# A change to a kernel

A Trainium2 kernel in raw Bass. Each change is traced through the code before it is run; then its result is given, and at the end why.

## The inputs

From the reference program:

~~~python
D_MODEL = 1024
BATCH = 1
SEQ = 1024
DEPTH = 1
CTX_LEN = 256
GRID_W = 64
D_MIX = D_MODEL
MLSTM_HEADS = 4
MLSTM_HEAD_DIM = D_MODEL // 8
D_MLSTM = MLSTM_HEADS * MLSTM_HEAD_DIM
FOURIER_GROUPS = 8
FOURIER_GROUP_DIM = (D_MIX - D_MLSTM) // FOURIER_GROUPS
D_FOURIER = FOURIER_GROUPS * FOURIER_GROUP_DIM
N_DIRS = 2
N_GATE_COLS = N_DIRS * 2 * MLSTM_HEADS
D_IN_PROJ = 4 * D_MLSTM + N_GATE_COLS + D_FOURIER
SPLITS = (2 * D_MLSTM, 3 * D_MLSTM, 4 * D_MLSTM, 4 * D_MLSTM + N_GATE_COLS)
CHUNK = 128
CONV_K = 3
N_EXPERTS = 64
TOP_K = 8
D_EXPERT = D_MODEL // 4
ROUTED_SCALE = 2.5
EXPERT_BLOCK = 128
DEEPNORM_ALPHA = (2.0 * DEPTH) ** 0.25
DEEPNORM_BETA = (8.0 * DEPTH) ** -0.25
LN_EPS = 1e-5
kernel_name = "hybrid_mlstm_fourier_moe_diffusion_block"
_drawn_inputs = setup_inputs
def setup_inputs(seed: int = 0) -> dict:
    key = jax.random.key(seed)
    ks = jax.random.split(key, 24)
    def nrm(k, shape, scale):
        return scale * jax.random.normal(k, shape, jnp.float32)
    f_bias = jnp.linspace(3.0, 6.0, MLSTM_HEADS, dtype=jnp.float32)
    gate_b = jnp.stack([nrm(ks[9], (DEPTH, N_DIRS, MLSTM_HEADS), 0.1),
                        f_bias + nrm(ks[10], (DEPTH, N_DIRS, MLSTM_HEADS), 0.1)], axis=2)
    return {
        "x": nrm(ks[0], (BATCH, SEQ, D_MODEL), 1.0),
        "c": nrm(ks[1], (BATCH, D_MODEL), 1.0),
        "ctx": nrm(ks[2], (BATCH, CTX_LEN, D_MODEL), 1.0),
        "c_ctx": nrm(ks[3], (D_MODEL,), 1.0),
        "w_ada": nrm(ks[4], (DEPTH, D_MODEL, 6 * D_MODEL), 0.5 * D_MODEL ** -0.5),
        "b_ada": nrm(ks[5], (DEPTH, 6 * D_MODEL), 0.02),
        "w_in": nrm(ks[6], (DEPTH, D_MODEL, D_IN_PROJ), D_MODEL ** -0.5),
        "conv_w": nrm(ks[7], (DEPTH, CONV_K, CONV_K, 2 * D_MLSTM), 1.0 / CONV_K),
        "conv_b": nrm(ks[8], (DEPTH, 2 * D_MLSTM), 0.02),
        "gate_b": gate_b,
        "head_g": 1.0 + nrm(ks[11], (DEPTH, D_MLSTM), 0.02),
        "w_out": nrm(ks[12], (DEPTH, D_MIX, D_MODEL), DEEPNORM_BETA * D_MIX ** -0.5),
        "ln1_g": 1.0 + nrm(ks[13], (DEPTH, D_MODEL), 0.02),
        "ln1_b": nrm(ks[14], (DEPTH, D_MODEL), 0.02),
        "w_router": nrm(ks[15], (DEPTH, D_MODEL, N_EXPERTS), D_MODEL ** -0.5),
        "router_bias": nrm(ks[16], (DEPTH, N_EXPERTS), 0.01),
        "w_expert_gu": nrm(ks[17], (DEPTH, N_EXPERTS, D_MODEL, 2 * D_EXPERT), D_MODEL ** -0.5),
        "w_expert_down": nrm(ks[18], (DEPTH, N_EXPERTS, D_EXPERT, D_MODEL), DEEPNORM_BETA * D_EXPERT ** -0.5),
        "w_shared_gu": nrm(ks[19], (DEPTH, D_MODEL, 2 * D_EXPERT), D_MODEL ** -0.5),
        "w_shared_down": nrm(ks[20], (DEPTH, D_EXPERT, D_MODEL), DEEPNORM_BETA * D_EXPERT ** -0.5),
        "ln2_g": 1.0 + nrm(ks[21], (DEPTH, D_MODEL), 0.02),
        "ln2_b": nrm(ks[22], (DEPTH, D_MODEL), 0.02),
    }
def setup_inputs(seed=0):
    import zlib
    import numpy as np
    out = dict(_drawn_inputs(seed))
    spreads = {}
    factors = {'ctx': 7.257,
     'c_ctx': 5.605,
     'conv_b': 8.0,
     'head_g': 33.219,
     'ln2_g': 7.511,
     'ln2_b': 7.771}
    for name, (base, spread) in spreads.items():
        noise = np.random.default_rng([zlib.crc32(name.encode()), seed]).standard_normal(out[name].shape)
        drawn = base * np.exp(spread * noise) if base else spread * noise
        out[name] = __import__('jax').numpy.asarray(drawn.astype(out[name].dtype))
    for name, factor in factors.items():
        out[name] = (out[name] * factor).astype(out[name].dtype)
    return out
~~~

## The kernel

This version passes the check below. Parts that the changes do not touch are left out, as marked.

~~~python
from contextlib import ExitStack
import numpy as np
import concourse.bass as bass
from concourse import mybir
P = 128
D = 1024
KT = D // P
SEQ = 1024
CTX = 256
NTC = CTX // P
NTX = SEQ // P
NT = NTC + NTX
# ... lines 13 to 19 left out
DE = 256
# ... lines 21 to 23 left out
WE = KT * 2 * DE + (DE // P) * D
# ... lines 25 to 82 left out
def build(nc, a, out):
    ctx = ExitStack()
    with ctx:
# ... lines 86 to 93 left out
        A0, B0, C0, D0 = 0, 10240, 19496, 40000
        arena_base = (nc.sbuf_base + 31) // 32 * 32
        arena = sb("arena", ARENA)
        def at(o, n):
            return arena[:, o:o + n]
# ... lines 99 to 129 left out
        def overlay(name, o, cols, dt):
            return nc.alloc_sbuf_tensor_at(name, [P, cols], dt, offset=arena_base + 4 * o)
# ... lines 132 to 135 left out
        def bank(i):
            return psum[:, 512 * i:512 * i + 512]
        ada = [at(C0, 8192).rearrange("p (k n) -> p k n", k=8), at(C0 + 8192, 8192).rearrange("p (k n) -> p k n", k=8)]
        piece = [at(D0, 4096).rearrange("p (k n) -> p k n", k=4), at(D0 + 4096, 4096).rearrange("p (k n) -> p k n", k=4)]
        xin = [at(B0 + 1024 * t, 1024) for t in range(9)] + [at(D0 + 4096, 1024)]
# ... lines 141 to 189 left out
        tT = at(C0 + 8192, 8192).rearrange("p (k n) -> p k n", k=8)
# ... lines 191 to 209 left out
        onehot = overlay("onehot", C0, NOH * 2 * TOPK * P, mybir.dt.float16)[:, :].rearrange("p (b v k n) -> p b v k n", b=NOH, v=2, k=TOPK)
        oneP, oneB = onehot[:, :, 0], onehot[:, :, 1]
        counting = overlay("counting", C0 + 16384, 2 * P + 512 + NE, F32R)
        lt_r, ones_r = counting[:, 0:P], counting[:, P:2 * P]
        mask_r, mask_sum = counting[:, 2 * P:2 * P + 512], counting[:, 2 * P + 512:2 * P + 512 + NE]
        Ttmp = at(C0 + 16384, P)
        idxT = sb("idxT", P + 3, U32)
# ... lines 217 to 226 stand in the diff
        xh = overlay("split_rows", MX, 4 * 1024 + 4 * P, F32R)
# ... lines 228 to 231 left out
        raw = overlay("raw_weights", D0 - WE, 2 * WE, F32)
# ... lines 233 to 235 left out
        g2B, lg2, lb2 = (at(D0 - WE + i * 1024, 1024) for i in range(3))
# ... lines 237 to 242 left out
        yres = [at(4 * WE + 1024 * i, 1024) for i in range(6)] + [at(MX + 4096 + 4 * P, 1024), at(MX + 4096 + 4 * P + 1024, 1024)]
        assert 4 * WE + 6 * 1024 <= MX + 4096 and MX + 4096 + 4 * P + 2048 <= D0 - WE
        x1_in = [at(D0 - WE + 4096 + 1024 * i, 1024) for i in range(6)] + [at(A0 + 8192 + 1024 * i, 1024) for i in range(2)]
        hot = overlay("token_onehots", D0 - WE + 10240, 2 * SEQ, F32R)[:, :].rearrange("p (b j n) -> p b j n", b=2, j=NTX)
        YBANKS = (psum[:, 2 * 512:4 * 512], psY, psum[:, 0:1024])
        x1_dram = nc.dram_tensor("x1_rows", [SEQ, D], F32, kind="Internal").ap()
        t_dram = nc.dram_tensor("t_rows", [SEQ, XW], F32, kind="Internal").ap()
        y_dram = nc.dram_tensor("sum_rows", [SEQ, D], F32, kind="Internal").ap()
        spare = nc.dram_tensor("spare_rows", [NBUF, D], F32, kind="Internal").ap()
        grow = nc.dram_tensor("modulation_rows", [4, D], F32, kind="Internal").ap()
# ... lines 253 to 257 left out
        def drows(w, n0, n1):
            return w.rearrange("(p k) n -> p k n", k=8)[:, :, n0:n1]
# ... lines 260 to 268 left out
        PIECES = [(m, h) for m in (2, 3, 4, 5) for h in range(2)]
# ... lines 270 to 275 stand in the diff
        GROUPS = [(0, 2), (2, 4), (6, 4)]
# ... lines 277 to 279 left out
        ROWS_ZERO, RF_READY, COLA_READY, W_READY, E_READY, I_READY, RM_READY, DGL_READY, COLS_READY = range(24, 33)
# ... lines 281 to 287 stand in the diff
        @block.sync
        def _(sp):
            sp.dma_start(ccol[:, :], a["cc"]).then_inc(S("c_in"), 16)
            for m in range(2):
# ... lines 292 to 298 stand in the diff
            load_x(range(2))
# ... lines 300 to 306 left out
            def load_piece(i):
# ... lines 308 to 310 left out
                sp.dma_start(piece[i % 2], drows(a["w_ada"], m * D, (m + 1) * D)[:, 4 * h:4 * h + 4, :]).then_inc(S(f"piece_in{i % 2}"), 16)
            sp.dma_start(wf, drows(a["w_f"], 0, DF)).then_inc(S("wf_in"), 16)
            load_piece(0)
            sp.wait_ge(S("ada_mm"), 2)
            for g in range(3):
                sp.dma_start(mrows[g], a["b_ada"][0:1, (g + 2) * D:(g + 3) * D]).then_inc(S("brow_in"), 16)
# ... lines 317 to 320 left out
            sp.dma_start(mrows[3], a["b_ada"][0:1, 5 * D:6 * D]).then_inc(S("brow_in"), 16)
            for i in range(2, 8):
                load_piece(i)
            sp.dma_start(wqk, drows(a["w_qk"], 0, D)).then_inc(S("wqk_in"), 16)
# ... lines 325 to 330 left out
            sp.dma_start(wvog, drows(a["w_vog"], 0, 1040)).then_inc(S("wvog_in"), 16)
# ... lines 332 to 339 left out
            def load_job(x):
# ... lines 341 to 344 left out
                sp.dma_start(bcast[x % 3].rearrange("p v h n -> p (v h n)"), job_rows[d, s:s + 1, :].to_broadcast([P, 2 * DM])).then_inc(S(f"job_in{x % 3}"), 16)
# ... lines 346 to 348 left out
            sp.dma_start(hgB, a["head_g"].to_broadcast([P, DM])).then_inc(S("hg_in"), 16)
# ... lines 350 to 358 left out
            sp.dma_start(g1B, grow[0:1, :].to_broadcast([P, D])).then_inc(S("rows1_in"), 16)
            sp.dma_start(lg1, a["ln1_g"].to_broadcast([P, D])).then_inc(S("rows1_in"), 16)
            sp.dma_start(lb1, a["ln1_b"].to_broadcast([P, D])).then_inc(S("rows1_in"), 16)
            sp.wait_ge(S("mix_ready"), NTX)
            sp.dma_start(sh2B, grow[1:2, :].to_broadcast([P, D])).then_inc(S("rows1_in"), 16)
            sp.dma_start(sc2B, grow[2:3, :].to_broadcast([P, D])).then_inc(S("rows1_in"), 16)
            def store_tile(j):
                sp.wait_ge(S("ln_ready"), j + 1)
                sp.dma_start(t_dram[P * j:P * j + P, 0:D], lnt[:, j % 2, :]).then_inc(S(f"t_out{j % 2}"), 16)
                sp.dma_start(x1_dram[P * j:P * j + P, :], x1[:, j % 2]).then_inc(S(f"x1_out{j % 2}"), 16)
            for j in range(NTX):
# ... lines 370 to 386 stand in the diff
                return sp.value_load(cols(tbl, o + T_X, 1), min_val=0, max_val=NE - 1)
            def load_gu(e, i):
                sp.dma_start(raw[:, WE * (1 - i):WE * (1 - i) + 4096], a["w_gu"][expert_rows(e), :], max_dma_last_dim=4 * D).then_inc(S(f"gu_in{i}"), 16)
            def load_dn(e, i):
                sp.dma_start(raw[:, WE * (1 - i) + 4096:WE * (1 - i) + WE], a["w_dn"][expert_rows(e), :]).then_inc(S(f"dn_in{i}"), 16)
# ... lines 392 to 397 stand in the diff
                if j == 3:
# ... lines 399 to 402 left out
                if j == 6:
                    sp.wait_ge(S("sgu_done"), NTX)
# ... lines 405 to 409 left out
                sp.dma_start(y_dram[P * j:P * j + P, :], yB[:, j % 2, :]).then_inc(S(f"acc_out{j % 2}"), 16)
# ... lines 411 to 426 left out
            sp.wait_ge(S("dn_in1"), pairs_of * 16)
# ... lines 428 to 434 stand in the diff
                sp.dma_start(x1_in[j], x1_dram[P * j:P * j + P, :]).then_inc(S("rows2_in"), 16)
            sp.dma_start(lg2, a["ln2_g"].to_broadcast([P, D])).then_inc(S("rows2_in"), 16)
            sp.dma_start(lb2, a["ln2_b"].to_broadcast([P, D])).then_inc(S("rows2_in"), 16)
            rest_of = sp.value_load(pairs_rest[0:1, 0:1], min_val=NE // 2 - 1, max_val=MAXB // 2 - 1)
# ... lines 439 to 448 stand in the diff
            sp.wait_ge(S("out_done"), 16 * NTX)
        @block.gpsimd
        def _(pool):
# ... lines 452 to 495 left out
            for q, (s, d, t) in enumerate(JOBS):
# ... lines 497 to 501 left out
                pool.tensor_tensor(vw[:, q % 2], V[:, t], COL[:, c0:c0 + 4].unsqueeze(2).to_broadcast([P, 4, VW]), ALU.mult).then_inc(S("vw_ready"), 1)
# ... lines 503 to 517 left out
            for i in range(2):
                pool.dma_start(spare[i:i + 1, :], cst[0:1, 0:D]).then_inc(S(f"added{i}"), 16)
            pool.wait_ge(S("route_step"), IDX_READY)
            for i in range(2):
                pool.wait_ge(S(f"t_out{i}"), 64)
# ... lines 523 to 565 left out
        def _(act):
            def copy(o, i):
                return act.activation(o, i, ACT.Copy)
# ... lines 569 to 579 left out
            for i in range(8):
# ... lines 581 to 583 left out
                if i == 6:
                    act.wait_ge(S("front_dve"), MROW_READY_0 + 3)
                    act.dma_start(grow[0:3, :].rearrange("r n -> (r n)").unsqueeze(0), arena[0:1, C0 + 9216:C0 + 12288]).then_inc(S("mrow_out"), 16)
            act.wait_ge(S("front_dve"), MROW_READY_0 + 4)
            act.dma_start(grow[3:4, :], mrows[3]).then_inc(S("mrow_out"), 16)
            for c in range(4):
                act.wait_ge(S("front_mm"), AB_DONE_0 + 2 * c + 1)
                copy(G[0][:, c], bank(2 * (c % 2)).rearrange("p (s n) -> p s n", s=4)).then_inc(S("ab_act"), 1)
            act.wait_ge(S("front_mm"), AB_DONE_0 + 9)
            copy(GX, bank(4)[0:1, :].rearrange("p (c n) -> p c n", c=4)).then_inc(S("ab_act"), 1)
            for c in range(4):
                for g, w in ((0, NEV), (1, NOD)):
# ... lines 596 to 598 left out
                    copy(qtmp[:, g, 0:w], bank((4 if c % 2 else 0) + 2 * g + 1)[:, 0:w]).then_inc(S("front_evac"), 1)
            act.wait_ge(S("cbuf_zero"), 2)
            act.wait_ge(S("small_in"), 48)
            for c in range(9):
                if c < 8:
                    for q, (cc, part) in enumerate(QKJOBS):
# ... lines 605 to 611 left out
                        if part < 2:
                            copy(cbuf[c % 2][:, 1 + 8 * part:9 + 8 * part, 1:65], bank(q % 4).rearrange("p (r c) -> p r c", r=8)).then_inc(S("front_evac"), 1)
                        else:
                            copy(cbufc[:, 1:257], bank(q % 4)[:, 0:256]).then_inc(S("front_evac"), 1)
# ... lines 616 to 621 left out
            def values(t):
                act.wait_ge(S("v_done"), t + 1)
                copy(V[:, t, :, 0:DH], bank(4 + t % 2).rearrange("p (h n) -> p h n", h=4)).then_inc(S("v_evac"), 1)
# ... lines 625 to 628 left out
            for r, (o0, o1, w) in enumerate(GATEPARTS):
                act.wait_ge(S("g_done"), r + 1)
                copy(Rf[0:4, o0:o0 + w], bank(r)[64:68, 0:w]).then_inc(S("rl_step"), 1)
                copy(Rf[32:36, o1:o1 + w], bank(r)[96:100, 0:w][:, ::-1]).then_inc(S("rl_step"), 1)
# ... lines 633 to 673 left out
            for n_, j in enumerate(HTILES):
                if n_ % 2 == 0:
                    act.wait_ge(S("mixt_done"), n_ + 1)
                    copy(mixT[:, 0:4, P * j:P * j + P], bank(MIXBANKS[0]).rearrange("p (h n) -> p h n", h=4)).then_inc(S("mlp_evac"), 1)
            def t_evac(j):
                act.wait_ge(S("tt_done"), j + 1)
                for h in range(2):
                    ins = copy(tT[:, 4 * h:4 * h + 4, P * j:P * j + P], bank(h).rearrange("p (k n) -> p k n", k=4))
                ins.then_inc(S("mlp_evac"), 1)
            def shared_silu(j):
                act.wait_ge(S("sgu_done"), j + 1)
# ... lines 685 to 721 stand in the diff
                    copy(xTh[p], psY).then_inc(S("m_xh"), 1)
                else:
                    copy(xTh[p], psum[:, 0:1024]).then_inc(S("m_xh"), 1)
            def h_high(b):
                act.wait_ge(S("m_ht"), b + 1)
                copy(hTh, bank(7)[:, 0:2 * P]).then_inc(S("m_hh"), 1)
            def y_evac(b, p):
                act.wait_ge(S("block_done"), b + 2)
                act.wait_ge(S(f"added{p}"), 8 * (b - p) + 16)
                copy(yB[:, p], psY).then_inc(S("m_y"), 1)
            def silu(b, p):
                act.wait_ge(S("m_gu"), b + 1)
                act.activation(sg[:, p], bank(3 + p)[:, 0:DE], ACT.Silu).then_inc(S("m_sg"), 1)
# ... lines 735 to 774 left out
            for b in range(2):
                act.wait_ge(S("z_ready"), b + 1)
                copy(zh[b], z_full[b]).then_inc(S("z_high"), 1)
            for j in range(NTX):
# ... lines 779 to 782 left out
                act.activation(ymean[:, j:j + 1], ysum[:, j:j + 1], ACT.Copy, scale=-1.0 / D).then_inc(S("y_step"), 1)
# ... lines 784 to 786 left out
        def _(pe):
            mm = pe.matmul
# ... lines 789 to 974 left out
            def head_transposes(n_):
                j = HTILES[n_]
                pe.wait_ge(S("mix_ready"), n_ + 1)
                if n_ >= 2:
                    pe.wait_ge(S("mix_dve") if n_ % 2 else S("mlp_evac"), n_ // 2)
                for h in range(4):
                    ins = pe.transpose(bank(MIXBANKS[n_ % 2])[:, P * h:P * h + P], H[:, j, P * h:P * h + P], ident)
                ins.then_inc(S("mixt_done"), 1)
# ... lines 983 to 988 left out
            pe.wait_ge(S("mlp_evac"), NTX // 2)
            pe.wait_ge(S("mix_dve"), NTX // 2)
            pe.wait_ge(S("wout_in"), 16)
            def t_transposes(i):
                pe.wait_ge(S("ln_ready"), i + 1)
                if i >= 1:
                    pe.wait_ge(S("mlp_evac"), TT_EVAC_0 + i)
                else:
                    pe.wait_ge(S("y_read"), 3)
                for k in range(8):
                    ins = pe.transpose(bank(k // 4)[:, P * (k % 4):P * (k % 4) + P], lnt[:, i % 2, k::8], ident)
                ins.then_inc(S("tt_done"), 1)
            for j in range(NTX):
# ... lines 1002 to 1005 left out
                if j == 3:
                    t_transposes(0)
# ... lines 1008 to 1053 stand in the diff
            mm(below, lt_r, mkv, start=True, stop=True)
            for i in range(NTX - 1):
# ... lines 1056 to 1074 stand in the diff
                    pe.wait_ge(S("m_xb"), b)
                elif b == 1:
# ... lines 1077 to 1079 left out
                for k in range(8):
                    ins = pe.transpose(bank(5 + k // 4 if isinstance(b, int) and b == 1 else k // 4)[:, P * (k % 4):P * (k % 4) + P], xg[:, p, 0:D][:, k::8], ident)
                ins.then_inc(S("m_xt"), 1)
            def part(par, low, o):
                return cols(wsplit, (1 - par) * (2 * WE) + (WE * low + o), 512)
            def gate_up(b, p, par, e):
                pe.wait_ge(S("m_xb"), b + 1)
                for k in range(8):
                    if k % 2 == 0:
                        pe.wait_ge(S("lo_split"), 6 * e + (k // 2 + 1))
                    xk, xl = (x[:, P * k:P * k + P] for x in (xTh[p], xTl[p]))
# ... lines 1091 to 1137 left out
            for j in range(NTX):
# ... lines 1139 to 1141 left out
                by_pe = j % 2 == 1
                if by_pe:
# ... lines 1144 to 1150 stand in the diff
                for b in range(2):
                    pe.wait_ge(S("z_split"), b + 1)
                    for h in range(2):
                        mm(y[h], hot[:, b, j], zh[b][:, 512 * h:512 * h + 512], start=(b == 0 and not by_pe), stop=False)
                        mm(y[h], hot[:, b, j], zl[b][:, 512 * h:512 * h + 512], start=False, stop=False)
                pe.wait_ge(S("y_ready"), j + 1)
                for h in range(2):
                    ins = mm(y[h], ident, yres[j][:, 512 * h:512 * h + 512], start=False, stop=True)
                ins.then_inc(S("y_acc"), 1)
        @block.vector
        def _(dve):
# ... lines 1162 to 1171 left out
            def norm(t):
                dve.wait_ge(S("rstd_ready"), t + 1)
                ts(xin[t], xin[t], mv[:, 2 * t:2 * t + 1], rstd[:, t:t + 1], ALU.subtract, ALU.mult).then_inc(S("xn_ready"), 1)
            def u_evac(g):
                t0, nt = GROUPS[g]
                w = 0 if g else 1
                for k in range(1, 8, 2):
                    dve.wait_ge(S("tr_done"), 8 * g + k + 1)
# ... lines 1180 to 1186 stand in the diff
                if t >= 1:
                    norm(t - 1)
# ... lines 1189 to 1411 left out
            for n_, j in enumerate(HTILES):
                if n_ % 2 == 1:
                    dve.wait_ge(S("mixt_done"), n_ + 1)
                    dve.tensor_copy(mixT[:, 0:4, P * j:P * j + P], bank(MIXBANKS[1]).rearrange("p (h n) -> p h n", h=4)).then_inc(S("mix_dve"), 1)
            dve.wait_ge(S("rows1_in"), 80)
            dve.wait_ge(S("mixt_done"), NTX)
# ... lines 1418 to 1426 left out
            def first_norm(j):
                y = ytmp[:, j % 2]
                dve.wait_ge(S("y_rstd"), j + 1)
                link(stt(y, y, mvj[:, j % 2, 0:1], lg1, ALU.subtract, ALU.mult))
                if j >= 2:
                    dve.wait_ge(S(f"x1_out{j % 2}"), 16 * (j // 2))
                link(stt(x1[:, j % 2], y, rstd[:, j % 2:j % 2 + 1], lb1, ALU.mult, ALU.add))
                moments(x1[:, j % 2], mvk[:, j % 2], "x1_mv", hst[:, 0:12])
            def second_norm(j):
                dve.wait_ge(S("x1_rstd"), j + 1)
                if j >= 2:
                    dve.wait_ge(S(f"t_out{j % 2}"), 16 * (j // 2))
# ... lines 1439 to 1464 stand in the diff
                dve.wait_ge(S(f"t_out{i}"), 64)
            dve.tensor_copy(lt_r, cst[:, C_LT:C_LT + P])
            dve.tensor_copy(ones_r, ones)
            ts(mask_r, rp, -BIG, None, ALU.is_equal).then_inc(S("route_step"), 1)
# ... lines 1469 to 1479 stand in the diff
            link(dve.tensor_copy(nbf, cnti))
            link(ts(nbf[:, 0:1], nbf[:, 0:1], 1.0, None, ALU.max))
            link(dve.tensor_tensor_scan(bend, nbf, zr, 0.0, ALU.add, ALU.add))
            link(tt(bbase, bend, nbf, ALU.subtract))
            link(ts(bbase, bbase, float(P), 1.0, ALU.mult, ALU.add))
            link(tt(t3(sl), t3(bank(0)), bbase.unsqueeze(1).to_broadcast([P, 8, NE]), ALU.add))
# ... lines 1486 to 1492 left out
            link(dve.tensor_copy(b8, b8i))
# ... lines 1494 to 1499 stand in the diff
            link(tt(lastp, lastp, cst[:, C_P:C_P + 1], ALU.min))
# ... lines 1501 to 1513 left out
            def table_experts():
                dve.wait_ge(S("route_mm"), POS_DONE_0 + 2)
                dve.tensor_copy(tbl[:, T_X:T_X + P], bank(1)[0:1, P:2 * P])
                link(dve.tensor_copy(expert, bank(1)[0:1, 0:P]))
                link(tt(first[:, 1:P], expert[:, 1:P], expert[:, 0:P - 1], ALU.not_equal))
                link(dve.memset(first[:, 0:1], 1.0))
            def table_words():
                link(dve.tensor_tensor_scan(ordinal, first, zrow[0:1, :], 0.0, ALU.add, ALU.add))
                link(ts(more_come, ordinal, nfill[0:1, NE - 1:NE], None, ALU.is_lt))
                link(tt(first, first, more_come, ALU.mult))
                link(stt(first, first, 64.0, ordinal, ALU.mult, ALU.add))
                link(stt(first, expert, 128.0, first, ALU.mult, ALU.add))
                link(ts(tbl[:, T_WORD:T_WORD + P], first, -1.0, None, ALU.add))
                link(dve.memset(tbl[:, P:P + 2], 0))
            def onehots(j):
                if j >= NOH:
                    dve.wait_ge(S("onehot_used"), j - NOH + 1)
                tt(oneP[:, j % NOH], iota.unsqueeze(1).to_broadcast([P, TOPK, P]),
                   p8[:, TOPK * j:TOPK * j + TOPK].unsqueeze(2).to_broadcast([P, TOPK, P]), ALU.is_equal)
                for k in range(TOPK):
# ... lines 1534 to 1554 stand in the diff
                dve.wait_ge(S("m_xh"), b + 1)
                dve.tensor_copy(gcol[:, p:p + 1], xg[:, p, D:XW][:, bass.ds((w >> 7) & 63, 1)])
                if isinstance(b, int) and b == 1:
                    tt(xTl[p], psY, xTh[p].bitcast(F32), ALU.subtract).then_inc(S("m_xb"), 1)
                else:
                    tt(xTl[p], psum[:, 0:1024], xTh[p].bitcast(F32), ALU.subtract).then_inc(S("m_xb"), 1)
            def h_low(b):
                dve.wait_ge(S("m_hh"), b + 1)
                tt(hTl, bank(7)[:, 0:2 * P], hTh.bitcast(F32), ALU.subtract).then_inc(S("m_hT"), 1)
            def w_low(e, par, chunks):
                for c in chunks:
                    dve.wait_ge(S("hi_split"), 6 * e + (c + 1))
                    high = cols(wsplit, (1 - par) * (2 * WE) + 1024 * c, 1024).bitcast(F32)
                    tt(cols(wsplit, (1 - par) * (2 * WE) + (WE + 1024 * c), 1024), cols(raw, (1 - par) * WE + 1024 * c, 1024), high,
                       ALU.subtract).then_inc(S("lo_split"), 1)
            def h_rows(b, p):
# ... lines 1571 to 1577 stand in the diff
            h_rows(0, 0)
            def step(b, p, w0, w1, w2):
                h_low(b - 1)
                x_low(b + 1, 1 - p, w2)
                if w0 is None:
                    w_low(1, 1, range(4, 6))
# ... lines 1584 to 1590 left out
                with dve.If_ne(dve.to_reg(first), 0):
                    w_low(e1, par1, range(2, 4))
            step(1, 1, None, word(1), word(2))
            rest = dve.value_load(pairs_rest[0:1, 0:1], min_val=NE // 2 - 1, max_val=MAXB // 2 - 1)
            with dve.Fori(0, rest) as i:
                w0, w1, w2 = word(2 * i + 1), word(2 * i + 2), word(2 * i + 3)
                step(2 * i + 2, 0, w0, w1, w2)
# ... lines 1598 to 1604 stand in the diff
            link(dve.tensor_copy(token, idxT[:, bass.ds(2 * rest, 2)]))
            for b in range(2):
                for j in range(NTX):
                    ins = ts(hot[:, b, j], iota, token[:, b:b + 1], -float(P * j), ALU.subtract, ALU.is_equal)
            link(ins)
            dve.wait_ge(S("block_done"), 2 * rest + 3)
            tt(z_full[1], psum[:, 0:1024], g2B, ALU.mult).then_inc(S("z_ready"), 1)
            link(ts(alphaI, ident, ALPHA, None, ALU.mult))
            def z_low(b):
                dve.wait_ge(S("z_high"), b + 1)
                tt(zl[b], z_full[b], zh[b].bitcast(F32), ALU.subtract).then_inc(S("z_split"), 1)
            def finish(i):
                y = YBANKS[i % 3]
                dve.wait_ge(S("y_mv"), NTX + i + 1)
                stt(yres[i], y, ymean[:, i:i + 1], lg2, ALU.add, ALU.mult).then_inc(S("y_used"), 1)
                dve.wait_ge(S("y_used"), i + 1)
                dve.wait_ge(S("y_rstd"), NTX + i + 1)
                stt(yres[i], yres[i], rstd[:, i:i + 1], lb2, ALU.mult, ALU.add).then_inc(S("out_ready"), 1)
# ... lines 1623 to 1629 stand in the diff
                    link(tt(y, y, g2B, ALU.mult))
# ... lines 1631 to 1637 stand in the diff
                if j >= 2:
# ... lines 1639 to 1683 left out
~~~

## The check

Each version is built for the chip and then run in the instruction-level simulator with its race detector on. The run must end, and the outputs must be finite and agree with the reference within bounds. A version can fail by a data race, a semaphore race, a deadlock, NaN or inf, wrong values, a read of memory that it has not written, or a refusal by the build. The simulator fills memory that was never written with NaN and refuses most reads of bytes that still belong to an earlier tile.

## Change 1, to the kernel above

~~~diff
--- before.py
+++ after.py
@@ -217,10 +217,17 @@
         tbl = sb("tbl", 2 * P + 2, I32, parts=1)
         T_WORD, T_X = 0, P + 2
         pairs_rest = sb("pairs_rest", 3, I32, parts=1)
-        sgL, hxL, hTL = (at(A0 + 8192 + 512 * i, 512).rearrange("p (b n) -> p b n", b=2) for i in range(3))
-        hTL = hTL.rearrange("p b (k n) -> p b k n", k=2)
-        wsgu = at(A0 + 2048, 4096).rearrange("p (k n) -> p k n", k=8)
-        wsd = at(A0 + 6144, 2048).rearrange("p (k n) -> p k n", k=2)
+        sgL = at(C0 + 7256, 512).rearrange("p (b n) -> p b n", b=2)
+        hxL = at(C0 + 3072, 512).rearrange("p (b n) -> p b n", b=2)
+        hTL = overlay("shared_hT", C0 + 3584, 1024, F32R)[:, :].rearrange("p (v b k n) -> p v b k n", v=2, b=2, k=2)
+        hTLh, hTLl = hTL[:, 0], hTL[:, 1]
+        wsgu = at(A0 + 2048, 4096)
+        wsguh, wsgul = (overlay(f"shared_gu_{v}", o, 4096, F32R) for v, o in (("high", A0 + 6144), ("low", A0 + 2048)))
+        wsd = at(B0, 2048)
+        wsdh, wsdl = (overlay(f"shared_down_{v}", o, 2048, F32R) for v, o in (("high", A0), ("low", B0)))
+        tfull = overlay("t_full", C0 + 8192, 8192, F32)[:, :].rearrange("p (k n) -> p k n", k=8)
+        tlow = overlay("t_low", C0 + 8192, 8192, F32R)[:, :].rearrange("p (k n) -> p k n", k=8)
+        thigh = [overlay(f"t_high{i}", o, 1024, F32R)[:, :].rearrange("p (k n) -> p k n", k=8) for i, o in enumerate((C0 + 19008, C0 + 17216))]
         wsplit = overlay("split_weights", A0, 4 * WE, F32R)
         xg = at(4 * WE, 2 * XW).rearrange("p (b n) -> p b n", b=2)
         MX = 4 * WE + 2 * XW
@@ -270,6 +277,7 @@
         ROWBANKS = ((6, 7), (0, 1), (2, 3), (6, 7))
         SUM_BEHIND = (2, 4, 5, 7)
         XG = [t // 2 for t in range(NT)]
+        YG = [0, 1, 2, 2, 3, 3, 3, 3]
         GATEPARTS = [(CTX, CTX + 512, 512), (CTX + 512, CTX, 512), (0, 0, CTX)]
         PROJ = [psN, psY, psX] + [psY if j % 2 else psN for j in range(3, NTX)]
         MIXBANKS = (0, 7)
@@ -281,7 +289,7 @@
         RF_EVAC, RL_READY = 6, 9
         KM_DONE_0 = 8
         TT_EVAC_0, SC_READY_0 = 4, 12
-        POS_DONE_0 = 1
+        POS_DONE_0 = 0
         MODC_MM_0, ROW_MM_0 = 2, 3
         block = ctx.enter_context(nc.Block())
         S = sem
@@ -292,7 +300,7 @@
                 sp.dma_start(rows01[m], a["b_ada"][0:1, m * D:(m + 1) * D].to_broadcast([2, D])).then_inc(S("b_in"), 16)
             def load_x(tiles):
                 for t in tiles:
-                    sp.dma_start(xin[t], a["toks"][P * t:P * t + P, :]).then_inc(S(f"x_in{XG[t]}"), 16)
+                    sp.dma_start(xin[t], a["toks"][P * t:P * t + P, :]).then_inc(S(f"tile_in{XG[t]}"), 16)
             def load_ada(m, h):
                 sp.dma_start(ada[m][:, 4 * h:4 * h + 4, :], drows(a["w_ada"], m * D, (m + 1) * D)[:, 4 * h:4 * h + 4, :]).then_inc(S(f"ada_in{2 * m + h}"), 16)
             load_ada(0, 0)
@@ -370,17 +378,14 @@
                 if j >= 2:
                     sp.wait_ge(S("res_used"), j - 1)
                 sp.dma_start(xres[:, j % 2, :], a["toks"][P * (NTC + j):P * (NTC + j + 1), :]).then_inc(S(f"xres_in{j % 2}"), 16)
-                if j == 4:
+                if j == 1:
                     sp.wait_ge(S("mixt_done"), NTX)
                     sp.dma_start(wr, drows(a["w_router"], 0, NE)).then_inc(S("ws_in"), 16)
                     sp.dma_start(rbB, a["router_bias"].to_broadcast([P, NE])).then_inc(S("ws_in"), 16)
-                    sp.dma_start(wsgu, drows(a["w_shared_gu"], 0, 2 * DE)).then_inc(S("ws_in"), 16)
-                if j == 6:
-                    sp.dma_start(wsd, a["w_shared_down"].rearrange("(p k) n -> p k n", k=2)).then_inc(S("ws_in"), 16)
+                    sp.dma_start(wsgu.rearrange("p (k n) -> p k n", k=8), drows(a["w_shared_gu"], 0, 2 * DE)).then_inc(S("ws_in"), 16)
                 if j >= 2:
                     store_tile(j - 2)
             store_tile(NTX - 2)
-            store_tile(NTX - 1)
             def expert_rows(e):
                 return slice(e * P, e * P + P) if isinstance(e, int) else bass.ds(e * P, P)
             def expert_of(o):
@@ -392,6 +397,9 @@
             sp.wait_ge(S("proj_done"), NTX)
             load_gu(0, 0)
             load_dn(0, 0)
+            sp.wait_ge(S("x1_mv"), NTX)
+            sp.dma_start(wsd.rearrange("p (k n) -> p k n", k=2), a["w_shared_down"].rearrange("(p k) n -> p k n", k=2)).then_inc(S("wsd_in"), 16)
+            store_tile(NTX - 1)
             sp.wait_ge(S("route_step"), WT_READY)
             sp.dma_start(t_dram[0:SEQ, D:XW].rearrange("(t p) n -> p t n", p=P), wt.rearrange("p (t n) -> p t n", t=8)).then_inc(S("pad_out"), 16)
             for j in range(NTX):
@@ -428,7 +436,7 @@
             sp.sem_inc(S("dn_ready"), 1)
             filled_of = sp.value_load(pairs_rest[0:1, 2:3], min_val=TOPK, max_val=NE)
             sp.wait_ge(S("lo_split"), filled_of * 6)
-            sp.dma_start(g2B, grow[3:4, :].to_broadcast([P, D])).then_inc(S("g2_in"), 16)
+            sp.dma_start(g2B, grow[3:4, :].to_broadcast([P, D])).then_inc(S("tail_in"), 16)
             for i in range(2):
                 sp.wait_ge(S(f"x1_out{i}"), 64)
             for j in range(6):
@@ -439,10 +447,11 @@
             sp.wait_ge(S("experts_done"), 1)
             sp.wait_ge(S("m_ht"), 2 * rest_of + 2)
             for j in range(NTX):
-                sp.dma_start(yres[j], y_dram[P * j:P * j + P, :]).then_inc(S(f"y_in{j}"), 16)
+                sp.dma_start(yres[j], y_dram[P * j:P * j + P, :]).then_inc(S(f"tile_in{YG[j]}"), 16)
             sp.wait_ge(S("block_done"), 2 * rest_of + 3)
+            sp.wait_ge(S("tail_in"), 16)
             for j in range(6, NTX):
-                sp.dma_start(x1_in[j], x1_dram[P * j:P * j + P, :]).then_inc(S("x1_late"), 16)
+                sp.dma_start(x1_in[j], x1_dram[P * j:P * j + P, :]).then_inc(S("tail_in"), 16)
             for j in range(NTX):
                 sp.wait_ge(S("out_ready"), j + 1)
                 sp.dma_start(out[P * j:P * j + P, :], yres[j]).then_inc(S("out_done"), 16)
@@ -685,37 +694,60 @@
                 act.activation(sgL[:, j % 2], bank(3 + j % 2)[:, 0:DE], ACT.Silu).then_inc(S("s_sg"), 1)
             def shared_hT(j):
                 act.wait_ge(S("sht_done"), j + 1)
-                copy(hTL[:, j % 2], bank(7)[:, 0:2 * P].rearrange("p (k n) -> p k n", k=2)).then_inc(S("s_hT"), 1)
+                if j >= 2:
+                    act.wait_ge(S("sdown_done"), j - 1)
+                copy(hTLh[:, j % 2], bank(7)[:, 0:2 * P].rearrange("p (k n) -> p k n", k=2)).then_inc(S("s_hT"), 1)
             def shared_y(j):
                 act.wait_ge(S("sdown_done"), j + 1)
                 if j >= 2:
                     act.wait_ge(S(f"acc_out{j % 2}"), 16 * (j // 2))
                 copy(yB[:, j % 2], psY).then_inc(S("sy_act"), 1)
-            def shared_out(j):
-                shared_hT(j)
-                shared_y(j)
+            def t_high(j):
+                act.wait_ge(S("mlp_evac"), TT_EVAC_0 + j + 1)
+                if j >= 2:
+                    act.wait_ge(S("sgu_done"), j - 1)
+                copy(thigh[j % 2], tT[:, :, P * j:P * j + P]).then_inc(S("t_high"), 1)
             def w_high(par, chunks):
                 for c in chunks:
                     copy(cols(wsplit, (1 - par) * (2 * WE) + 1024 * c, 1024), cols(raw, (1 - par) * WE + 1024 * c, 1024)).then_inc(S("hi_split"), 1)
+            act.wait_ge(S("ws_in"), 48)
+            act.wait_ge(S("mixt_done"), NTX)
+            for c in range(4):
+                copy(wsguh[:, 1024 * c:1024 * c + 1024], wsgu[:, 1024 * c:1024 * c + 1024]).then_inc(S("ws_hi"), 1)
             for j in range(NTX - 2):
                 t_evac(j)
+            t_high(0)
+            t_evac(NTX - 2)
             shared_silu(0)
-            t_evac(NTX - 2)
             t_evac(NTX - 1)
-            act.wait_ge(S("route_mm"), 1)
+            act.wait_ge(S("wsd_in"), 16)
+            for i in range(2):
+                act.wait_ge(S(f"x1_out{i}"), 64)
+            for c in range(2):
+                copy(wsdh[:, 1024 * c:1024 * c + 1024], wsd[:, 1024 * c:1024 * c + 1024]).then_inc(S("ws_hi"), 1)
+            act.wait_ge(S("routed"), NTX)
             act.activation(sc, bank(2), ACT.Sigmoid).then_inc(S("mlp_evac"), 1)
+            for i in range(2):
+                act.wait_ge(S(f"t_out{i}"), 64)
+            t_high(1)
+            t_high(2)
             for j in range(1, NTX):
                 shared_silu(j)
-                shared_out(j - 1)
+                shared_hT(j - 1)
+                if j >= 2:
+                    shared_y(j - 2)
+                if j + 2 < NTX:
+                    t_high(j + 2)
+            shared_hT(NTX - 1)
             act.wait_ge(S("table_ready"), 1)
             act.wait_ge(S("pad_out"), 16)
             act.wait_ge(S("gu_ready"), 1)
             w_high(0, range(2))
-            shared_hT(NTX - 1)
+            shared_y(NTX - 2)
             w_high(0, range(2, 4))
+            shared_y(NTX - 1)
             act.wait_ge(S("dn_ready"), 1)
             w_high(0, range(4, 6))
-            shared_y(NTX - 1)
             def x_high(b, p):
                 act.wait_ge(S("m_xt"), b + 1)
                 if isinstance(b, int) and b == 1:
@@ -1008,46 +1040,61 @@
                 if j >= 3:
                     t_transposes(j - 2)
             def shared_gu(j):
-                pe.wait_ge(S("mlp_evac"), TT_EVAC_0 + j + 1)
+                pe.wait_ge(S("t_low"), j + 1)
                 if j < 2:
                     pe.wait_ge(S("y_read"), NTX - 1)
                 for k in range(8):
-                    ins = mm(bank(3 + j % 2), tT[:, k, P * j:P * j + P], wsgu[:, k, :], start=(k == 0), stop=(k == 7))
+                    xk, xl = thigh[j % 2][:, k], tlow[:, k, P * j:P * j + P]
+                    wh, wl = (w[:, 512 * k:512 * k + 512] for w in (wsguh, wsgul))
+                    mm(bank(3 + j % 2), xk, wh, start=(k == 0), stop=False)
+                    mm(bank(3 + j % 2), xk, wl, start=False, stop=False)
+                    ins = mm(bank(3 + j % 2), xl, wh, start=False, stop=(k == 7))
                 ins.then_inc(S("sgu_done"), 1)
-            def shared_down(j):
+            def shared_turn(j):
                 pe.wait_ge(S("s_hx"), j + 1)
+                if j >= 1:
+                    pe.wait_ge(S("s_hTl"), j)
                 for k in range(2):
                     ins = pe.transpose(bank(7)[:, P * k:P * k + P], hxL[:, j % 2, k::2], ident)
                 ins.then_inc(S("sht_done"), 1)
-                pe.wait_ge(S("s_hT"), j + 1)
+            def shared_down(j):
+                pe.wait_ge(S("s_hTl"), j + 1)
                 if j >= 1:
                     pe.wait_ge(S("sy_act"), j)
                 else:
                     pe.wait_ge(S("y_read"), NTX)
+                    pe.wait_ge(S("ws_lo"), 6)
                 for h in range(2):
                     for k in range(2):
-                        ins = mm(bank(5 + h), hTL[:, j % 2, k], wsd[:, k, 512 * h:512 * h + 512], start=(k == 0), stop=(k == 1))
+                        o = 1024 * k + 512 * h
+                        wh, wl = (w[:, o:o + 512] for w in (wsdh, wsdl))
+                        mm(bank(5 + h), hTLh[:, j % 2, k], wh, start=(k == 0), stop=False)
+                        mm(bank(5 + h), hTLh[:, j % 2, k], wl, start=False, stop=False)
+                        ins = mm(bank(5 + h), hTLl[:, j % 2, k], wh, start=False, stop=(k == 1))
                 ins.then_inc(S("sdown_done"), 1)
             def route_tile(j):
                 pe.wait_ge(S("mlp_evac"), TT_EVAC_0 + j + 1)
                 for k in range(8):
                     ins = mm(bank(2)[:, NE * j:NE * j + NE], tT[:, k, P * j:P * j + P], wr[:, k, :], start=(k == 0), stop=(k == 7))
-                return ins
+                    if k == 7:
+                        ins.then_inc(S("routed"), 1)
             def slots_of(j):
                 pe.wait_ge(S("onehot_ready"), j + 1)
                 for k in range(TOPK):
                     ins = mm(bank(2)[:, 0:P], oneP[:, j % NOH, k], oneB[:, j % NOH, k], start=(j == 0 and k == 0), stop=(j == NTX - 1 and k == TOPK - 1), skip_group_check=True)
                 ins.then_inc(S("onehot_used"), 1)
-            pe.wait_ge(S("ws_in"), 64)
+            pe.wait_ge(S("ws_in"), 48)
             for j in range(NTX - 2):
                 route_tile(j)
+            t_transposes(NTX - 2)
+            pe.wait_ge(S("ws_lo"), 4)
             shared_gu(0)
-            t_transposes(NTX - 2)
             route_tile(NTX - 2)
             t_transposes(NTX - 1)
-            route_tile(NTX - 1).then_inc(S("route_mm"), 1)
+            route_tile(NTX - 1)
             shared_gu(1)
-            shared_down(0)
+            shared_turn(0)
+            shared_gu(2)
             pe.wait_ge(S("route_step"), MASK_READY)
             mkv = mask_r.rearrange("p (j e) -> p j e", j=8)
             below = bank(0).rearrange("p (j e) -> p j e", j=8)
@@ -1056,19 +1103,32 @@
                 mm(below[:, i + 1:], ones_r, mkv[:, i].unsqueeze(1).to_broadcast([P, NTX - 1 - i, NE]), start=False, stop=True, skip_group_check=True)
             pe.wait_ge(S("mask_sum"), 1)
             mm(bank(1)[:, 0:NE], ones_r, mask_sum, start=True, stop=True).then_inc(S("route_mm"), 1)
-            shared_gu(2)
+            shared_turn(1)
+            shared_down(0)
+            shared_gu(3)
+            shared_turn(2)
             shared_down(1)
-            shared_gu(3)
-            shared_down(2)
+            shared_gu(4)
+            shared_turn(3)
             pe.wait_ge(S("route_step"), EB_READY)
             mm(bank(1)[0:1, 0:P], ebc, ident, start=True, stop=True)
             mm(bank(1)[0:1, P:2 * P], xid, ident, start=True, stop=True).then_inc(S("route_mm"), 1)
-            for j in range(4):
-                slots_of(2 * j)
-                slots_of(2 * j + 1)
-                shared_gu(4 + j)
-                shared_down(3 + j)
-            shared_down(NTX - 1)
+            slots_of(0)
+            shared_down(2)
+            for j in (5, 6):
+                shared_gu(j)
+                shared_turn(j - 1)
+                slots_of(2 * j - 9)
+                slots_of(2 * j - 8)
+                shared_down(j - 2)
+            shared_gu(7)
+            for j in (5, 6, 7):
+                slots_of(j)
+            shared_turn(6)
+            shared_down(5)
+            shared_turn(7)
+            shared_down(6)
+            shared_down(7)
             def x_transposes(b, p, landed):
                 pe.wait_ge(S(f"gathered{p}"), landed)
                 if not isinstance(b, int):
@@ -1144,7 +1204,7 @@
                     if j < 6:
                         pe.wait_ge(S("rows2_in"), 128)
                     else:
-                        pe.wait_ge(S("x1_late"), 32)
+                        pe.wait_ge(S("tail_in"), 48)
                     pe.wait_ge(S("z_split"), 1)
                     for h in range(2):
                         mm(y[h], alphaI, x1_in[j][:, 512 * h:512 * h + 512], start=True, stop=False)
@@ -1180,7 +1240,7 @@
                     ts(uT[:, k, P * t0:P * (t0 + nt)], bank((8 * g + k) % 4)[:, 0:P * nt], modc[:, 16 + 2 * k + w:17 + 2 * k + w],
                        modc[:, 2 * k + w:2 * k + w + 1], ALU.mult, ALU.add).then_inc(S("uT_dve"), 1)
             def measure(t):
-                dve.wait_ge(S(f"x_in{XG[t]}"), 16 * XG.count(XG[t]))
+                dve.wait_ge(S(f"tile_in{XG[t]}"), 16 * XG.count(XG[t]))
                 moments(xin[t], mv[:, 2 * t:2 * t + 2], "mv_ready", hst if t % 2 else stats)
             for t in range(NT - 2):
                 measure(t)
@@ -1439,26 +1499,49 @@
                     dve.wait_ge(S("tt_done"), j - 1)
                 link(stt(lnt[:, j % 2], x1[:, j % 2], mvk[:, j % 2, 0:1], sc2B, ALU.subtract, ALU.mult))
                 stt(lnt[:, j % 2], lnt[:, j % 2], rstd[:, 2 + j % 2:3 + j % 2], sh2B, ALU.mult, ALU.add).then_inc(S("ln_ready"), 1)
+            def shared_gu_low(c):
+                dve.wait_ge(S("ws_hi"), c + 1)
+                o = slice(1024 * c, 1024 * c + 1024)
+                tt(wsgul[:, o], wsgu[:, o], wsguh[:, o].bitcast(F32), ALU.subtract).then_inc(S("ws_lo"), 1)
+            def t_split(j):
+                dve.wait_ge(S("t_high"), j + 1)
+                dve.wait_ge(S("routed"), j + 1)
+                o = slice(P * j, P * j + P)
+                tt(tlow[:, :, o], tfull[:, :, o], thigh[j % 2].bitcast(F32), ALU.subtract).then_inc(S("t_low"), 1)
             for j in range(NTX):
                 residual(j)
                 if j >= 1:
                     second_norm(j - 1)
                 first_norm(j)
+                if 2 <= j < 6:
+                    shared_gu_low(j - 2)
+            t_split(0)
             second_norm(NTX - 1)
             def t3(x):
                 return x.rearrange("p (j e) -> p j e", j=8)
             def shared(j):
                 dve.wait_ge(S("s_sg"), j + 1)
                 tt(hxL[:, j % 2], sgL[:, j % 2], bank(3 + j % 2)[:, DE:2 * DE], ALU.mult).then_inc(S("s_hx"), 1)
+            def shared_low(j):
+                dve.wait_ge(S("s_hT"), j + 1)
+                tt(hTLl[:, j % 2], bank(7)[:, 0:2 * P].rearrange("p (k n) -> p k n", k=2), hTLh[:, j % 2].bitcast(F32), ALU.subtract).then_inc(S("s_hTl"), 1)
             shared(0)
+            for c in range(2):
+                dve.wait_ge(S("ws_hi"), c + 5)
+                o = slice(1024 * c, 1024 * c + 1024)
+                tt(wsdl[:, o], wsd[:, o], wsdh[:, o].bitcast(F32), ALU.subtract).then_inc(S("ws_lo"), 1)
             dve.wait_ge(S("mlp_evac"), SC_READY_0 + 1)
-            dve.wait_ge(S("ws_in"), 64)
+            dve.wait_ge(S("ws_in"), 48)
             link(dve.memset(zr, 0.0))
             link(tt(t3(bs), t3(sc), rbB.unsqueeze(1).to_broadcast([P, 8, NE]), ALU.add))
             for j in range(8):
                 link(dve.max(m8[:, 8 * j:8 * j + 8], bs[:, NE * j:NE * j + NE]))
                 link(dve.match_replace(rp[:, NE * j:NE * j + NE], m8[:, 8 * j:8 * j + 8], bs[:, NE * j:NE * j + NE], -BIG))
-                if j == 6:
+                if j == 1:
+                    t_split(1)
+                if j == 4:
+                    t_split(2)
+                if j == 7:
                     shared(1)
             dve.wait_ge(S("tt_done"), NTX)
             for i in range(2):
@@ -1469,11 +1552,13 @@
             dve.wait_ge(S("route_step"), MASK_READY)
             link(dve.tensor_reduce(n2, mask_r.bitcast(F32).rearrange("p (j e) -> p e j", j=8), AX, ALU.add))
             dve.tensor_copy(mask_sum, n2).then_inc(S("mask_sum"), 1)
+            shared_low(0)
             link(tt(wt, sc, mask_r.bitcast(F32), ALU.mult))
             link(dve.tensor_reduce(ssum, t3(wt), AX, ALU.add))
             link(dve.reciprocal(ssum, ssum))
             link(ts(ssum, ssum, ROUTED, None, ALU.mult))
             tt(t3(wt), t3(wt), ssum.unsqueeze(2).to_broadcast([P, 8, NE]), ALU.mult).then_inc(S("route_step"), 1)
+            t_split(3)
             dve.wait_ge(S("route_mm"), POS_DONE_0 + 1)
             link(ts(cnti, bank(1)[:, 0:NE], float(P - 1), None, ALU.add))
             link(ts(cnti, cnti, 7, None, ALU.arith_shift_right))
@@ -1494,6 +1579,7 @@
             dve.tensor_copy(p8, s8i).then_inc(S("route_step"), 1)
             dve.wait_ge(S("route_step"), SLOTS_READY)
             shared(2)
+            shared_low(1)
             link(ts(filled, nbf, 1.0, None, ALU.min))
             link(dve.tensor_tensor_scan(nfill, filled, zr, 0.0, ALU.add, ALU.add))
             link(ts(lastp, bend[:, NE - 1:NE], -1.0, None, ALU.add))
@@ -1534,21 +1620,37 @@
                     q = TOPK * j + k
                     ins = ts(oneB[:, j % NOH, k], iota, b8[:, q:q + 1], cst[:, C_TOK + q:C_TOK + q + 1], ALU.is_equal, ALU.mult)
                 ins.then_inc(S("onehot_ready"), 1)
-            for j in range(4):
-                onehots(2 * j)
-                onehots(2 * j + 1)
-                shared(3 + j)
-                if j == 0:
-                    table_experts()
-                if j == 1:
-                    table_words()
-            shared(NTX - 1)
+            t_split(4)
+            onehots(0)
+            shared(3)
+            shared_low(2)
+            t_split(5)
+            onehots(1)
+            table_experts()
+            onehots(2)
+            shared(4)
+            shared_low(3)
+            t_split(6)
+            onehots(3)
+            table_words()
+            onehots(4)
+            shared(5)
+            shared_low(4)
+            t_split(7)
+            onehots(5)
+            onehots(6)
+            shared(6)
+            shared_low(5)
+            onehots(7)
             dve.wait_ge(S("onehot_used"), NTX)
             link(ts(Ttmp, bank(2)[:, 0:P], 0.0, float(SEQ + 1), ALU.is_equal, ALU.mult))
             link(dve.memset(idxT[:, P:P + 3], SEQ))
             stt(idxT[:, 0:P], bank(2)[:, 0:P], -1.0, Ttmp, ALU.add, ALU.add).then_inc(S("route_step"), 1)
             dve.wait_ge(S("route_step"), IDX_READY)
             dve.sem_inc(S("table_ready"), 1)
+            shared(7)
+            shared_low(6)
+            shared_low(7)
             def word(b):
                 return word_of(dve, b)
             def x_low(b, p, w):
@@ -1571,7 +1673,9 @@
                 dve.wait_ge(S("m_xb"), b + 1)
                 dve.wait_ge(S("m_sg"), b + 1)
                 stt(hx[:, p], bank(3 + p)[:, DE:2 * DE], gcol[:, p:p + 1], sg[:, p], ALU.mult, ALU.mult).then_inc(S("m_hx"), 1)
-            w_low(0, 0, range(6))
+            w_low(0, 0, range(4))
+            dve.wait_ge(S("sdown_done"), NTX)
+            w_low(0, 0, range(4, 6))
             x_low(0, 0, word(0))
             x_low(1, 1, word(1))
             w_low(1, 1, range(4))
@@ -1598,7 +1702,7 @@
                 w3 = word(2 * i + 4)
                 step(2 * i + 3, 1, w1, w2, w3)
             h_low(2 * rest + 1)
-            dve.wait_ge(S("g2_in"), 16)
+            dve.wait_ge(S("tail_in"), 16)
             dve.wait_ge(S("block_done"), 2 * rest + 2)
             tt(z_full[0], psY, g2B, ALU.mult).then_inc(S("z_ready"), 1)
             token = den[:, 0:2]
@@ -1623,7 +1727,7 @@
             z_low(0)
             for j in range(NTX):
                 y = yres[j]
-                dve.wait_ge(S(f"y_in{j}"), 16)
+                dve.wait_ge(S(f"tile_in{YG[j]}"), 32 + 16 * YG.count(YG[j]))
                 if j % 2:
                     tt(y, y, g2B, ALU.mult).then_inc(S("y_ready"), 1)
                 else:
@@ -1631,7 +1735,7 @@
                     if j == 0:
                         dve.wait_ge(S("rows2_in"), 128)
                     if j == 6:
-                        dve.wait_ge(S("x1_late"), 32)
+                        dve.wait_ge(S("tail_in"), 48)
                     stt(y, x1_in[j], ALPHA, y, ALU.mult, ALU.add).then_inc(S("y_ready"), 1)
                 if j == 0:
                     z_low(1)
~~~

### Trace

1. Hunks in order.
 - Layout: sgL, hxL and hTL move; new high/low overlays for the shared weights and for t; wsd moves to B0.
 - YG is added, POS_DONE_0 goes 1→0, and x_in becomes tile_in.
 - Sync: wr, rbB and wsgu load at j==1; wsd loads later on wsd_in; store_tile(7) moves behind it.
 - Tail: g2_in and x1_late become tail_in; y_in becomes tile_in{YG}.
 - ACT: weight highs (ws_hi), t_high, new hT/y order.
 - PE: three-product gate/up and down, shared_turn split off, routed, new order.
 - DVE: shared_gu_low, t_split, shared_low, new order, w_low split around sdown_done.

2. Addresses in words: WE = 4096+2048 = 6144, so 4*WE = 24576.
 - wsguh is 6144..10240, wsgu/wsgul 2048..6144, wsdh 0..2048, wsd/wsdl 10240..12288.
 - hxL is 22568..23080, hTL 23080..24104 (2·2·2·128 = 1024 fits).
 - tT/tlow is 27688..35880, counting 35880..36712 (256+512+64), thigh[1] 36712..37736, thigh[0] 38504..39528.
 - sgL starts at 26752. XW is left out; 2*XW = 2176 would make that MX.
 - NOH is left out; three slots would end onehot at 22568, exactly where hxL starts. No overlap shows among the printed new buffers.

3. Does splitting expert 0 overwrite live shared data? par 0 puts highs at 12288..18432 and lows at 18432..24576. Low chunks 0..3 end at 22528, over the one-hots only, and DVE has passed `dve.wait_ge(S("onehot_used"), NTX)`. Chunks 4..5 cover hxL and hTL, and `dve.wait_ge(S("sdown_done"), NTX)` stands before them. par 1 writes 0..12288 over the shared weights; DVE's w_low(1,…) follows that wait, and ACT's printed order puts shared_y(7), with its sdown_done 8, first. Closed.

4. Can raw slot 1 (33856..40000) land on live tT or thigh? `sp.wait_ge(S("sgu_done"), NTX)` at j==6 covers PE, and t_low 8 precedes gu 7, so DVE's reads are covered too. The bodies at j==3 and j==6 are left out; which load stands where is not visible.

5. wsdh over 0..2048: ACT waits wsd_in and both x1_out at 64, and store_tile(7) waits ln_ready 8, after second_norm(7). wsd goes to B0 after x1_mv 8. The earlier tenants of B0, of thigh[0] and of wr are in left-out lines, so those moves cannot be judged fully. Each early load does keep `sp.wait_ge(S("mixt_done"), NTX)`.

6. In-place splits. wsgul overwrites wsgu only after ws_hi c+1, and ACT has read the chunk by then. tlow overwrites tT only after t_high j+1 and routed j+1: both other readers, ACT's copy and the router's matmuls, are finished. MATMULs complete in program order, so routed counts tiles. Input and output addresses coincide exactly in each `tensor_tensor`. Closed.

7. Ring reuse.
 - thigh[j%2]: t_high(j) waits sgu_done j-1, meaning tile j-2; that matmul waited t_low, so DVE's read is behind too.
 - hTLh: shared_hT(j) waits sdown_done j-1. hTLl follows s_hT.
 - hxL and sgL for tile j need turn(j-2) before gu(j). PE order: turn0, gu2, turn1, gu3, turn2, gu4, turn3, gu5, turn4, gu6, turn5, gu7. Holds for all.

8. PSUM. The Trainium skill's PSUM page says ACT and DVE reading one bank × quadrant together is also a collision. Bank 7: ACT reads, then DVE after `dve.wait_ge(S("s_hT"), j + 1)`, then PE's next turn after s_hTl j. Banks 3/4: DVE reads after s_sg, and gu(j) follows turn(j-2), which waits s_hx. Banks 5/6: down(j) waits sy_act j. Each group has one start per bank, and no other group opens in it meanwhile. Closed.

9. Deadlock, start. DVE at j=2 needs ws_hi 1; ACT needs ws_in 48 (three loads: 48), issued at sync j==1 with no res_used wait. t_split(0) needs t_high 1, after t_evac(5), and routed 1. PE's gu0 needs t_low 1 and ws_lo 4 (DVE j=2..5). ln_ready 8 follows t_split(0), so T7, t_evac(7), store_tile(7), ws_hi 6 and the sigmoid all follow. mlp_evac is 4+8+1 = 13 = SC_READY_0+1.

10. Middle trips. ACT's t_high(1), t_high(2) need sgu_done 1 at most; DVE's t_split(1), t_split(2) follow. gu1, turn0 and gu2 (t_low 3) precede the mask matmuls. s_hT 1 feeds shared_low(0), placed after mask_sum and before the wait on route_mm 1; PE reaches that increment after gu2. t_split(3) needs t_high 4, after silu(1) and hT(0). shared(2) needs gu2 only; shared_low(1) needs turn1, which has s_hx 2 and s_hTl 1.
 t_split(5) needs t_high 6, after y(1), after down1 with s_hTl 2. table_experts needs route_mm 2, after gu4 (t_low 5) and turn3 (s_hTl 3), both already produced. t_split(6) needs y(2), down2, slots(0): onehots(0) is done.

11. End, taking three slots. onehots(6) needs onehot_used 4: slots(3) follows gu6 (t_low 7) and turn5 (s_hx 6, s_hTl 5), all supplied. t_split(7) needs y(3), down3 behind slots 1,2. onehot_used 8 needs down4 (s_hTl 5, sy_act 4) and gu7. Then turn6 has s_hx 7; down5, y(5), shared(7), turn7, low 7 follow. down7 waits sy_act 7, from y(6), after table_ready, which DVE raises before shared(7), and gu_ready. gu_ready's increment is unseen. No printed cycle.

12. Counts. route_mm now first rises at mask_sum's matmul, and POS_DONE_0+1 = 1, +2 = 2 match. tile_in0 reaches 32+16 = 48; tile_in3 is waited at 32+64 = 96, the full sum of its two `xin` loads and four `yres` loads. The first-phase waits ask 32, complete long before. tail_in: sync waits 16 before issuing the late two, so 16 means g2B and 48 means all. The DMA page's warning about two DMAs filling one count is met by waiting for full totals.

13. Legality. Matmul operands thigh, wsguh, wsgul, tlow, hTLh, hTLl, wsdh, wsdl are all F32R and are written under F32R views before reading. Each DVE subtract has at most one PSUM input, and its SBUF inputs start in partition 0. Outputs are 512 columns, one bank. The dropped low·low product is tiny. Closed.

14. The riskiest printed access is tlow over tT, closed by `dve.wait_ge(S("routed"), j + 1)` with t_high. The residual risk is the unseen former tenants of the moved buffers. Forecast: it passes.

Verdict before the run: it passes the check (chance of passing: 75 in 100).

### Result

The version read memory that it had not written, or went out of bounds.

~~~text
RuntimeError: Attempt to read data for sbuf tensor t_full_56 (id: 47) accessed memory that's potentially conflicting with
  - arena (line 87, 
~~~

## Trying a fix

The message names `t_full` (the suffix 56 and id 47 are its own) as the tensor being read, and `arena`, declared at line 87, as a conflicting owner; the rest is cut. `tfull` covers words C0+8192 to C0+16384, the bytes of `tT`, but no printed line writes through it. `t_evac` on ACT fills them through `tT`, a view of `arena`. DVE's only `tfull` read, in `t_split`, therefore asks for bytes that belong to another tensor, whatever its waits. The change set this off by adding the alias and reading it. The read must use the tensor that wrote the bytes, `tT`. `wsgu` is likewise read as `arena` while `wsgul` is written over it. The other new overlays, `thigh`, `tlow`, `hTL` and the weight halves, are written through the names that read them.

~~~diff
--- before.py
+++ after.py
@@ -226,5 +226,4 @@
         wsd = at(B0, 2048)
         wsdh, wsdl = (overlay(f"shared_down_{v}", o, 2048, F32R) for v, o in (("high", A0), ("low", B0)))
-        tfull = overlay("t_full", C0 + 8192, 8192, F32)[:, :].rearrange("p (k n) -> p k n", k=8)
         tlow = overlay("t_low", C0 + 8192, 8192, F32R)[:, :].rearrange("p (k n) -> p k n", k=8)
         thigh = [overlay(f"t_high{i}", o, 1024, F32R)[:, :].rearrange("p (k n) -> p k n", k=8) for i, o in enumerate((C0 + 19008, C0 + 17216))]
@@ -1508,5 +1507,5 @@
                 dve.wait_ge(S("routed"), j + 1)
                 o = slice(P * j, P * j + P)
-                tt(tlow[:, :, o], tfull[:, :, o], thigh[j % 2].bitcast(F32), ALU.subtract).then_inc(S("t_low"), 1)
+                tt(tlow[:, :, o], tT[:, :, o], thigh[j % 2].bitcast(F32), ALU.subtract).then_inc(S("t_low"), 1)
             for j in range(NTX):
                 residual(j)
~~~

`tT` has the same address, shape and strides, and its bytes were last written through `arena`, so the refused read disappears. `tlow` takes over only tile j's columns, after `t_high` and `routed` have cleared their other readers; later tiles stay with `arena`. No count or space changes. The risk is a second fault behind this first stop: ownership tracked more coarsely than strided bytes, or an unseen tenant of a moved buffer. It probably passes. Chance of passing: 82 in 100.

The patched version was refused by the build.

~~~text
DOES NOT COMPILE: (TensorTensor: I-6193)Source Kernel "kernel:"File "kernel.py",line 1509 [INTERNAL_ERROR] [NCC_IBIR228] State buffer allocation failed: total size of tensors that need to be allocated in state buffer to execute I-6193 exceeds state buffer per-partition capacity.
Total accessed bytes per partition: 229640
Tensor details:
arena: 192768 Bytes per Partition and total of: 24674304 Bytes in SB
t_high0_57: 4096 Bytes per Partition and total of: 524288 Bytes in SB
t_low_56: 32768 Bytes per Partition and total of: 4194304 Bytes in SB
SB partition size: 229376
[cut]
~~~

### A second try, on top of the first

The build refused the first patch before the simulator ran, so its reading of the first message is untested; the patch fell short by using a source that is too large a tensor. The refused `TensorTensor` at line 1509 is `t_split`'s subtract. The build charges every tensor it touches in full, overlapping or not: `arena` 192768, `t_low` 32768 and `t_high0` 4096 make 229632. The message counts 229640, against a partition of 229376. The small `t_full` overlay avoided that sum, but nothing wrote it. A repair must keep `arena` out of the subtract and let writer and readers share one tensor. Defining `tT` itself as the overlay does both for `t_evac`, `t_high`, `route_tile` and `t_split` in one line. `shared_gu_low` has the same form but stays within capacity: 192768 + 2·16384 = 225536.

~~~diff
--- before.py
+++ after.py
@@ -188,5 +188,5 @@
         xres = at(B0 + 3072, 2048).rearrange("p (b n) -> p b n", b=2)
         ytmp = at(B0 + 5120, 2048).rearrange("p (b n) -> p b n", b=2)
-        tT = at(C0 + 8192, 8192).rearrange("p (k n) -> p k n", k=8)
+        tT = overlay("t_full", C0 + 8192, 8192, F32)[:, :].rearrange("p (k n) -> p k n", k=8)
         lnt = at(C0 + 16384, 2 * 1024).rearrange("p (b n) -> p b n", b=2)
         wr = at(C0 + 18432, 512).rearrange("p (k n) -> p k n", k=8)
~~~

The subtract now touches 32768 + 32768 + 4096 = 69632 bytes, and the router's matmul, with `wr` likely in `arena`, at most 225536. `t_evac` writes `t_full`, so every reader finds bytes its own tensor wrote; addresses, dtype and waits stay. The risk is a left-out line that reaches these bytes through `arena`, or ownership tracked by range rather than by strided bytes once `tlow` has taken one tile's columns. The simulator has still to run past the first stop. Chance of passing: 80 in 100.

The patched version passed the check.

The run confirms that ownership and the total both hold once `tT` is the overlay; it was not run on a chip. Addresses and waits are unchanged, so the patch only quiets the check, and gives nothing up. The first try's "No count or space changes" is false: the subtract's total rose from 69632 to 229632 bytes. The second try's "A repair must keep `arena` out of the subtract" is too strong: by the message's count, a `t_low` of at most 32504 bytes would fit beside `arena`.

## Why change 1 failed

In this check, most reads, the subtract's among them, must take bytes under the tensor that last wrote them. The rule comes from the check as stated and from the first message. Before the change, the printed readers of t, `shared_gu` and `route_tile`, used `tT`, the name that `t_evac` writes.

The second run shows another rule of the build: the tensors that one instruction touches are added up whole, even where they overlap, and the sum must fit in one partition.

On a chip (not run) only the checker objects: both names give the same words and the same 4-byte dtype, and `t_high` is raised by an ACT copy that itself waited for `mlp_evac`, so the data has landed. For the fault reported, the repair satisfies the check without altering any value.

The trace in hindsight. Step 6 went wrong. It closed with "Input and output addresses coincide exactly", which weighs addresses and semaphores but never asks under which tensor the first input was written. Step 2 had already merged the names as "tT/tlow" and left out `t_full`. Its "No overlap shows among the printed new buffers" is false, because the diff prints `tfull` and `tlow` as two new overlays on the same words. Step 13 then listed the new matmul operands as "written under F32R views before reading" and omitted the one new overlay that is only read.

The same diff shows the contrast, since `shared_gu_low` reads `wsgu`, an `at(...)` view, under its own name and writes only `wsgul`.

Step 3 is also loose: low chunks 0 to 3 cover words 18432 to 22528, while the one-hots begin at 19496, so "the one-hots only" is false for the first 1064 words. Step 14 picked the right place, the split of t in place, but closed it on `routed` and `t_high`, which order accesses and say nothing about ownership.

The first try asked the ownership question but not what its answer adds to the instruction's total. The patched version settles both by changing the name at its definition, where the writer and all the readers take it.

To carry over. When a change lays a new named overlay on bytes that an older view fills, check for each overlay that is read that the last write of those bytes went through that same tensor, by whatever view. Equal addresses and a sound semaphore order do not satisfy this checker. Before a repair swaps an overlay for a view of a larger tensor, add up the full sizes of the tensors that the instruction touches.
